# A change to a kernel

A Trainium2 kernel in raw Bass. Each change is traced through the code before it is run; then its result is given, and at the end why.

## The inputs

From the reference program:

~~~python
D_MODEL = 1024
BATCH = 1
SEQ = 512
DEPTH = 1
GLA_HEADS = 4
GLA_DK = 128
GLA_DV = 256
GLA_GATE_RANK = 16
GLA_GATE_NORM = 16.0
GLA_CHUNK = 64
SWA_HEADS = 16
SWA_KV_HEADS = 4
SWA_HEAD_DIM = 64
SWA_WINDOW = 128
SWA_BLOCK = 128
ROPE_THETA = 500000.0
ROPE_DIM = SWA_HEAD_DIM // 4
PEER_HEADS = 8
PEER_NKEYS = 128
PEER_EXPERTS = PEER_NKEYS * PEER_NKEYS
PEER_QDIM = 256
PEER_TOPK = 16
PEER_TOKEN_BLOCK = 128
NORM_EPS = 1e-6
GLA_KW = GLA_HEADS * GLA_DK
GLA_VW = GLA_HEADS * GLA_DV
SWA_QW = SWA_HEADS * SWA_HEAD_DIM
SWA_KVW = SWA_KV_HEADS * SWA_HEAD_DIM
IN_SPLITS = (GLA_KW, GLA_KW, GLA_VW, GLA_VW, GLA_GATE_RANK, SWA_QW, SWA_KVW, SWA_KVW, D_MODEL, D_MODEL)
IN_WIDTH = sum(IN_SPLITS)
IN_SPLIT_POINTS = tuple(int(v) for v in np.cumsum(IN_SPLITS)[:-1])
DEPTH_2 = 2
N_MIXERS = 2
GDN_K_HEADS = 8
GDN_V_HEADS = 16
GDN_HEAD_K = 128
GDN_HEAD_V = 128
GDN_CONV = 4
GDN_CHUNK = 64
GDN_QK = GDN_K_HEADS * GDN_HEAD_K
GDN_V = GDN_V_HEADS * GDN_HEAD_V
SC_CONV = 3
def setup_inputs(seed=0):
    out = dict(first_inputs(seed))
    for name, value in second_inputs(seed + 1).items():
        if name != "x":
            out[name + "_2"] = value
    return out
def setup_inputs(seed=0):
    import zlib
    import numpy as np
    out = dict(_drawn_inputs(seed))
    spreads = {}
    factors = {'gla_norm_g': 4.431,
     'q_norm_g': 8.0,
     'k_norm_g': 8.0,
     'attn_sinks': 8.0,
     'norm_ffn_g': 8.0}
    for name, (base, spread) in spreads.items():
        noise = np.random.default_rng([zlib.crc32(name.encode()), seed]).standard_normal(out[name].shape)
        drawn = base * np.exp(spread * noise) if base else spread * noise
        out[name] = __import__('jax').numpy.asarray(drawn.astype(out[name].dtype))
    for name, factor in factors.items():
        out[name] = (out[name] * factor).astype(out[name].dtype)
    return out
~~~

## The kernel

This version passes the check below. Parts that the changes do not touch are left out, as marked.

~~~python
from contextlib import ExitStack
import numpy as np
import concourse.bass as bass
from concourse import mybir
F32 = mybir.dt.float32
F32R = mybir.dt.float32r
U32 = mybir.dt.uint32
ALU = mybir.AluOpType
ACT = mybir.ActivationFunctionType
AX_X = mybir.AxisListType.X
P = 128
T = 512
NT = T // P
D = 1024
KD = D // P
EPS = 1e-6
C = 64
NCH = T // C
GLA_H, GLA_DK, GLA_DV, GLA_R = 4, 128, 256, 16
GLA_COLS = 2 * GLA_DK + 2 * GLA_DV
SWA_H, SWA_KV, HD = 16, 4, 64
GRP = SWA_H // SWA_KV
SWA_COLS = (GRP + 2) * HD
ROPE_HALF = 8
PEER_H, PEER_K, NKEYS = 8, 16, 128
EB = 4
# ... lines 27 to 46 left out
class Phase:
# ... lines 48 to 56 left out
    def sb(self, name, shape, dt=F32):
        return self.ctx.enter_context(self.nc.sbuf_tensor(f"{self.tag}_{name}", shape, dt))
    def psum(self, name="ps"):
        return self.ctx.enter_context(self.nc.psum_tensor(f"{self.tag}_{name}", [P, 8, 512], F32))
    def sem(self, name):
        self.sems.append(self.nc.alloc_semaphore(f"{self.tag}_{name}"))
        return self.sems[-1]
def norm_transposed(nc, tag, x, gain_dram, ident, hh, hl, load_from=None):
    with Phase(nc, tag) as ph:
# ... lines 66 to 72 left out
        gain_in, x_in, squared, mean_ok, root_ok, rstd_ok, scaled, turned, hi_ok, lo_ok = (
# ... lines 74 to 114 left out
def gla(nc, hh, hl, oa, ident, drams):
    w_dram, glr_dram, gk2_dram, bgk_dram, gain_dram, tri_dram, reset_dram = drams
    with Phase(nc, "gla") as ph:
        raw = ph.sb("raw", [P, KD, GLA_COLS])
        wh = ph.sb("wh", [P, KD, GLA_COLS], F32R)
        wl = ph.sb("wl", [P, KD, GLA_COLS], F32R)
# ... lines 121 to 156 left out
        glr_hi, glr_lo, glr_ok, glr_sb, gk_ok = (ph.sem(n) for n in ("glr_hi", "glr_lo", "glr_ok", "glr_sb", "gk_ok"))
        gate_v, gate_a, b_ok = ph.sem("gate_v"), ph.sem("gate_a"), ph.sem("b_ok")
        raw_in, w_hi, w_lo = ph.sem("raw_in"), ph.sem("w_hi"), ph.sem("w_lo")
        q_ok, k_ok, v_ok, r_ok = (ph.sem(n) for n in ("q_ok", "k_ok", "v_ok", "r_ok"))
        diff_ok, exp_ok, qk_scaled = ph.sem("diff_ok"), ph.sem("exp_ok"), ph.sem("qk_scaled")
        ke_turned, kend_ok, att_ok, attm_ok = (ph.sem(n) for n in ("ke_turned", "kend_ok", "att_ok", "attm_ok"))
        v_sb, r_sb, rg_ok = ph.sem("v_sb"), ph.sem("r_sb"), ph.sem("rg_ok")
        ds_ok, S_ok, o_ok, sq_ok, ms_ok, root_ok, rs_ok, og_ok = (
            ph.sem(n) for n in ("ds_ok", "S_ok", "o_ok", "sq_ok", "ms_ok", "root_ok", "rs_ok", "og_ok"))
        o_turned, oa_ok, oal_ok = ph.sem("o_turned"), ph.sem("oa_ok"), ph.sem("oal_ok")
# ... lines 167 to 171 left out
        with nc.Block() as block:
            @block.sync
            def _(sp):
                sp.dma_start(glr[:], glr_dram).then_inc(glr_in, 16)
                sp.dma_start(raw[:], w_dram[0]).then_inc(raw_in, 16)
# ... lines 177 to 179 left out
                def step(h):
                    sp.wait_ge(w_hi, h + 1)
                    sp.wait_ge(w_lo, h + 1)
                    sp.dma_start(raw[:], w_dram[h + 1]).then_inc(raw_in, 16)
# ... lines 184 to 186 left out
            def _(pool):
                pool.memset(wh[:].bitcast(F32)[:, :, 0:P], 0.0).then_inc(zeroed, 1)
                pool.memset(wl[:].bitcast(F32)[:, :, 0:P], 0.0).then_inc(zeroed, 1)
# ... lines 190 to 197 left out
            def _(act):
# ... lines 199 to 201 left out
                def split(h):
                    act.wait_ge(raw_in, 16 * (h + 1))
                    act.activation(wh[:], raw[:], ACT.Copy).then_inc(w_hi, 1)
# ... lines 205 to 245 left out
            def _(dve):
                def split(h):
                    dve.wait_ge(w_hi, h + 1)
                    dve.tensor_tensor(wl[:], raw[:], wh[:].bitcast(F32), ALU.subtract).then_inc(w_lo, 1)
                dve.wait_ge(glr_hi, 1)
                dve.tensor_tensor(gl[:, :, 0:GLA_R], glr[:], gh[:, :, 0:GLA_R].bitcast(F32), ALU.subtract).then_inc(glr_lo, 1)
# ... lines 252 to 259 left out
                dve.tensor_tensor(za, za, z[:], ALU.subtract).then_inc(gate_v, 1)
# ... lines 261 to 263 left out
                dve.scalar_tensor_tensor(z[:], z[:], 0.0, za, ALU.min, ALU.subtract).then_inc(pre, 1)
# ... lines 265 to 276 left out
                def step(h):
                    after(dve, exp_ok, 5 * h)
                    dve.tensor_tensor(dref, b[:, h, :, :], b[:, h, :, C // 2:C // 2 + 1].broadcast_to([P, NCH, C]),
                                      ALU.subtract).then_inc(diff_ok, 1)
                    dve.tensor_tensor(dend, b[:, h, :, C - 1:C].broadcast_to([P, NCH, C]), b[:, h, :, :],
                                      ALU.subtract).then_inc(diff_ok, 1)
# ... lines 283 to 318 left out
                    for e in range(2):
                        dve.wait_ge(oa_ok, 2 * h + e + 1)
                        dve.tensor_tensor(oa[1][:, h * 2 + e, :], ps[:, 6 + e, :], oa[0][:, h * 2 + e, :].bitcast(F32),
                                          ALU.subtract).then_inc(oal_ok, 1)
                steps(dve, GLA_H, step)
            @block.tensor
            def _(pe):
# ... lines 326 to 335 left out
                def step(h):
                    pe.wait_ge(w_hi, h + 1)
                    pe.wait_ge(w_lo, h + 1)
                    after(pe, S_ok, h * NS)
                    for bank, col, sem in ((0, 0, q_ok), (1, P, k_ok)):
# ... lines 341 to 343 left out
                        last.then_inc(sem, 1)
                    for bank, col, sem in ((2, 2 * P, v_ok), (4, 2 * P + GLA_DV, r_ok)):
# ... lines 346 to 353 left out
                        last.then_inc(sem, 1)
# ... lines 355 to 384 left out
def swa_heads(nc, hh, hl, qT, kT, v, ident, drams):
    w_dram, qg_dram, kg_dram, cos_dram, sin_dram = drams
    NH = GRP + 1
    with Phase(nc, "sh") as ph:
        raw = ph.sb("raw", [P, KD, SWA_COLS])
        wh = [ph.sb(f"wh{i}", [P, KD, SWA_COLS], F32R) for i in range(2)]
        wl = [ph.sb(f"wl{i}", [P, KD, SWA_COLS], F32R) for i in range(2)]
# ... lines 392 to 402 left out
        (small_in, raw_in, w_hi, w_lo, proj, sq_ok, pj_ok, v_ok, ss_ok, ms_ok, root_ok, rs_ok, normed, gained, r1, roped,
         dup, turned, qk_sb) = (ph.sem(n) for n in names)
# ... lines 405 to 408 left out
        with nc.Block() as block:
            @block.sync
            def _(sp):
                sp.dma_start(raw[:], w_dram[0]).then_inc(raw_in, 16)
# ... lines 413 to 417 left out
                for h in range(1, SWA_KV):
                    sp.wait_ge(w_hi, h)
                    sp.wait_ge(w_lo, h)
                    sp.dma_start(raw[:], w_dram[h]).then_inc(raw_in, 16)
            @block.scalar
            def _(act):
                def split(h):
                    act.wait_ge(raw_in, 16 * (h + 1))
                    if h >= 2:
                        act.wait_ge(proj, (h - 1) * NT)
                    act.activation(wh[h % 2][:], raw[:], ACT.Copy).then_inc(w_hi, 1)
# ... lines 429 to 451 left out
            def _(pool):
                for h in range(1, SWA_KV):
                    pool.wait_ge(w_hi, h + 1)
                    pool.tensor_tensor(wl[h % 2][:], raw[:], wh[h % 2][:].bitcast(F32), ALU.subtract).then_inc(w_lo, 1)
            @block.vector
            def _(dve):
                dve.wait_ge(w_hi, 1)
                dve.tensor_tensor(wl[0][:], raw[:], wh[0][:].bitcast(F32), ALU.subtract).then_inc(w_lo, 1)
# ... lines 460 to 486 left out
            def _(pe):
                def project(h):
                    pe.wait_ge(w_hi, h + 1)
                    pe.wait_ge(w_lo, h + 1)
# ... lines 491 to 508 left out
def swa_attend(nc, qT, kT, v, ob, ident, drams):
# ... lines 510 to 513 left out
    with Phase(nc, "swa") as ph:
# ... lines 515 to 521 left out
        (small_in, scored, masked, mx_ok, m_ok, negm, sd_ok, exp_ok, se_ok, dn_ok, rd_ok, p_ok, p_turned, pT_ok, pv_ok,
         ob_hi, ob_lo) = (ph.sem(n) for n in names.split())
        def sight(u):
            return slice(0, W) if u % NT else slice(P, W)
        with nc.Block() as block:
# ... lines 527 to 568 left out
            def _(dve):
                def soft(u):
# ... lines 571 to 584 left out
                    dve.tensor_tensor(sd[:, u, :], sinks[:, h, :], m[:, u, :], ALU.subtract).then_inc(sd_ok, 1)
# ... lines 586 to 639 left out
def merge(nc, hh, hl, oa, ob, mt, w_dram):
    with Phase(nc, "mrg") as ph:
        raw = [ph.sb(f"raw{u}", [P, 2, KD, P]) for u in range(2)]
        wh = [ph.sb(f"wh{u}", [P, 2, KD, P], F32R) for u in range(2)]
        wl = [ph.sb(f"wl{u}", [P, 2, KD, P], F32R) for u in range(2)]
# ... lines 645 to 648 left out
        raw_in, w_hi, w_lo, gemm, sig_ok, prod, sum_ok, mt_hi, mt_lo = (
            [ph.sem(f"{n}{u}") for u in range(2)] for n in
            ("raw_in", "w_hi", "w_lo", "gemm", "sig_ok", "prod", "sum_ok", "mt_hi", "mt_lo"))
        sum_ok, mt_hi, mt_lo = sum_ok[0], mt_hi[0], mt_lo[0]
        with nc.Block() as block:
            @block.sync
            def _(sp):
                def step(j):
                    for u in range(2):
                        after(sp, w_hi[u], j)
                        after(sp, w_lo[u], j)
                        sp.dma_start(raw[u][:], w_dram[j, u]).then_inc(raw_in[u], 16)
                steps(sp, KD, step)
            @block.scalar
            def _(act):
                def split(j, u):
                    act.wait_ge(raw_in[u], 16 * (j + 1))
                    after(act, gemm[u], 2 * j)
                    act.activation(wh[u][:], raw[u][:], ACT.Copy).then_inc(w_hi[u], 1)
# ... lines 668 to 680 left out
            def _(dve):
                def split(j, u):
                    dve.wait_ge(w_hi[u], j + 1)
                    dve.tensor_tensor(wl[u][:], raw[u][:], wh[u][:].bitcast(F32), ALU.subtract).then_inc(w_lo[u], 1)
                def step(j):
# ... lines 686 to 695 left out
                    dve.tensor_tensor(mt[1][:, j, :], mv[:], mt[0][:, j, :].bitcast(F32), ALU.subtract).then_inc(mt_lo, 1)
# ... lines 697 to 700 left out
            def _(pe):
                def step(j):
                    for u, branch in ((0, oa), (1, ob)):
                        pe.wait_ge(w_hi[u], j + 1)
                        pe.wait_ge(w_lo[u], j + 1)
                        after(pe, prod[u], j)
                        for half, moving in ((0, (hh, hl)), (1, branch)):
                            for k in range(KD):
                                last = mm3(pe, ps[:, 2 * u + half, :], (wh[u][:, half, k, :], wl[u][:, half, k, :]),
                                           (moving[0][:, k, :], moving[1][:, k, :]), k == 0, k == KD - 1)
                            last.then_inc(gemm[u], 1)
                steps(pe, KD, step)
def out_projection(nc, tag, src, kt, w_dram, res_dram, x, store, post_gain=None):
    CB = 256
    NB = D // CB
    with Phase(nc, tag) as ph:
        raw = ph.sb("raw", [P, kt, CB])
        wh = [ph.sb(f"wh{u}", [P, kt, CB], F32R) for u in range(2)]
# ... lines 719 to 724 stand in the diff
        if post_gain is not None:
            gain = ph.sb("gain", [P, D])
            res = flat(raw[:]).rearrange("p (n d) -> p n d", n=NT)
            junk = wh[0][:].rearrange("p a b -> p (a b)").rearrange("p (n d) -> p n d", n=NT)
        with nc.Block() as block:
            @block.sync
            def _(sp):
                for blk in range(NB):
# ... lines 733 to 739 stand in the diff
                    sp.dma_start(gain[:], post_gain.partition_broadcast(P)).then_inc(gain_in, 16)
                    sp.wait_ge(w_hi, NB)
                    sp.wait_ge(w_lo, NB)
                    sp.dma_start(res, res_dram.rearrange("(n p) d -> p n d", p=P)).then_inc(res_in, 16)
                for n in range(NT):
                    sp.wait_ge(x_ok, n + 1 if post_gain is not None else (NB - 1) * NT + n + 1)
                    sp.dma_start(store[n * P:(n + 1) * P, :], x[:, n, :]).then_inc(stored, 16)
                sp.wait_ge(stored, 16 * NT)
# ... lines 748 to 757 stand in the diff
                        act.wait_ge(y_ok, (NB - 1) * NT + n + 1)
                        act.activation(junk[:, n, :], x[:, n, :], ACT.Square, accum_out=ss[:, n:n + 1]).then_inc(sq_ok, 1)
                    act.wait_ge(ms_ok, 1)
                    act.activation(rt[:], ms[:], ACT.Sqrt).then_inc(root_ok, 1)
# ... lines 762 to 770 stand in the diff
                    dve.wait_ge(res_in, 16)
                for blk in range(NB):
                    for n in range(NT):
                        dve.wait_ge(gemm, blk * NT + n + 1)
                        cols = slice(blk * CB, (blk + 1) * CB)
                        bank = ps[:, blk % 2 * 4 + n, 0:CB]
                        if post_gain is None:
                            dve.tensor_tensor(x[:, n, cols], bank, x[:, n, cols], ALU.add).then_inc(x_ok, 1)
                        else:
                            dve.tensor_copy(x[:, n, cols], bank).then_inc(y_ok, 1)
                    if blk + 2 < NB:
                        split(blk + 2)
# ... lines 783 to 788 left out
                    dve.wait_ge(gain_in, 16)
                    for n in range(NT):
                        dve.scalar_tensor_tensor(x[:, n, :], x[:, n, :], rs[:, n:n + 1], gain[:], ALU.mult,
                                                 ALU.mult).then_inc(scaled, 1)
                    dve.wait_ge(res_in, 16)
                    for n in range(NT):
                        dve.wait_ge(scaled, n + 1)
                        dve.tensor_tensor(x[:, n, :], x[:, n, :], res[:, n, :], ALU.add).then_inc(x_ok, 1)
            @block.tensor
# ... lines 798 to 810 stand in the diff
def route(nc, hh, hl, iT, jT, gT, ident, drams):
    w_dram, keys_dram, iota_dram = drams
    K2 = PEER_K * PEER_K
    LOW = -3.4e38
    with Phase(nc, "rt") as ph:
        raw = ph.sb("raw", [P, KD, 2 * P])
        wh = ph.sb("wh", [P, KD, 2 * P], F32R)
        wl = ph.sb("wl", [P, KD, 2 * P], F32R)
        keys = ph.sb("keys", [P, 2, NKEYS])
        iota = ph.sb("iota", [P, NKEYS])
# ... lines 821 to 830 left out
        part = ph.sb("part", [P, 2, NT, PEER_K], U32)
# ... lines 832 to 840 left out
        names = ("small_in raw_in keys_in w_hi w_lo qp_ok qp_sb scored s0_ok m1 x1 r1 m2 x2 idf_ok cand_ok "
                 "cm1 cr1 cm2 cx part_ok partf_ok eq_ok hot_ok pick_ok sub_ok ex_ok den_ok rden_ok gate_ok turned out_ok").split()
        (small_in, raw_in, keys_in, w_hi, w_lo, qp_ok, qp_sb, scored, s0_ok, m1, x1, r1, m2, x2, idf_ok, cand_ok,
         cm1, cr1, cm2, cx, part_ok, partf_ok, eq_ok, hot_ok, pick_ok, sub_ok, ex_ok, den_ok, rden_ok, gate_ok,
         turned, out_ok) = (ph.sem(n) for n in names)
# ... lines 846 to 849 left out
        with nc.Block() as block:
            @block.sync
            def _(sp):
                sp.dma_start(raw[:], w_dram[0]).then_inc(raw_in, 16)
                sp.dma_start(keys[:], keys_dram[0]).then_inc(keys_in, 16)
                sp.dma_start(iota[:], iota_dram).then_inc(small_in, 16)
                with sp.Fori(0, PEER_H - 1) as h:
                    sp.wait_ge(w_hi, h + 1)
                    sp.wait_ge(w_lo, h + 1)
                    sp.dma_start(raw[:], w_dram[h + 1]).then_inc(raw_in, 16)
# ... lines 860 to 862 left out
            def _(act):
                def split(h):
                    act.wait_ge(raw_in, 16 * (h + 1))
                    act.activation(wh[:], raw[:], ACT.Copy).then_inc(w_hi, 1)
# ... lines 867 to 889 left out
            def _(pool):
                def step(h):
                    if h is not PEER_H - 1:
                        pool.wait_ge(w_hi, h + 2)
                        pool.tensor_tensor(wl[:], raw[:], wh[:].bitcast(F32), ALU.subtract).then_inc(w_lo, 1)
# ... lines 895 to 904 left out
            def _(dve):
                dve.wait_ge(w_hi, 1)
                dve.tensor_tensor(wl[:], raw[:], wh[:].bitcast(F32), ALU.subtract).then_inc(w_lo, 1)
# ... lines 908 to 913 left out
                def step(h):
# ... lines 915 to 933 left out
                    dve.tensor_copy(tick[:], iota[:, 0:1])
# ... lines 935 to 937 left out
                    if not (isinstance(h, int) and h == 0):
# ... lines 939 to 942 left out
                    dve.tensor_copy(tick[:], iota[:, 0:1])
# ... lines 944 to 948 left out
                    dve.tensor_copy(tick[:], iota[:, 0:1])
# ... lines 950 to 954 left out
                    dve.tensor_copy(tick[:], iota[:, 0:1])
# ... lines 956 to 960 left out
                    dve.tensor_tensor(sub[:], best[:], best[:, :, 0:1].broadcast_to([P, NT, PEER_K]),
                                      ALU.subtract).then_inc(sub_ok, 1)
                    dve.tensor_copy(tick[:], iota[:, 0:1])
# ... lines 964 to 967 left out
                    dve.tensor_scalar(part[:, 0, :, :], pos[:], 4, None, ALU.logical_shift_right)
                    dve.tensor_scalar(part[:, 1, :, :], pos[:], 15, None, ALU.bitwise_and).then_inc(part_ok, 1)
                    dve.wait_ge(part_ok, h + 1)
                    dve.tensor_copy(partf[:], part[:]).then_inc(partf_ok, 1)
                    dve.wait_ge(partf_ok, h + 1)
                    dve.wait_ge(idf_ok, h + 1)
                    for p in range(2):
                        last = dve.tensor_tensor(hot[p][:], partf[:, p, :, :].unsqueeze(3).broadcast_to(grid),
                                                 iota[:, 0:PEER_K].unsqueeze(1).unsqueeze(1).broadcast_to(grid), ALU.is_equal)
# ... lines 977 to 987 left out
            def _(pe):
                def step(h):
                    pe.wait_ge(w_hi, h + 1)
                    pe.wait_ge(w_lo, h + 1)
                    for p in range(2):
                        for k in range(KD):
                            last = mm3(pe, ps[:, p, :], (wh[:, k, p * P:(p + 1) * P], wl[:, k, p * P:(p + 1) * P]),
                                       (hh[:, k, :], hl[:, k, :]), k == 0, k == KD - 1)
# ... lines 996 to 998 left out
                    after(pe, s0_ok, h)
                    for n, p in pairs:
                        last = pe.matmul(bank(n, p), qp[:, p, n * P:(n + 1) * P], keys[:, p, :], start=True, stop=True)
                    last.then_inc(scored, 1)
                steps(pe, PEER_H, step)
                pe.wait_ge(gate_ok, PEER_H)
                pe.wait_ge(pick_ok, PEER_H)
                for i in range(3):
# ... lines 1007 to 1013 stand in the diff
    PER = GT // (2 * Q)
    with Phase(nc, "gm") as ph:
        iota = ph.sb("iota", [P, NKEYS])
        first = [ph.sb(f"first{u}", [P, Q, NKEYS]) for u in range(2)]
        second = [ph.sb(f"second{u}", [P, Q, NKEYS]) for u in range(2)]
        turn = ph.sb("turn", [P, 2])
        zero = ph.sb("zero", [P, 2 * Q])
        cols = ph.sb("cols", [P, 2 * Q])
        stage = [ph.sb("stage0", [P, NKEYS, GT]), last_stage]
        ps = ph.psum()
        zero_ok, iota_in, cols_ok = ph.sem("zero_ok"), ph.sem("iota_in"), ph.sem("cols_ok")
        rows_ok, pooled, built, staged = ([ph.sem(f"{n}{u}") for u in range(2)]
                                          for n in ("rows_ok", "pooled", "built", "staged"))
        groups = range(T // GT)
        def group_steps(eng, g, body):
            if g == 0:
                body(0, 0)
            with eng.Fori(0 if g else 1, PER) as q:
                body(g * PER + q, q)
        with nc.Block() as block:
# ... lines 1034 to 1039 stand in the diff
                    sp.dma_start(g_dram[g], stage[g % 2][:]).then_inc(stored[g % 2], 16)
                sp.wait_ge(stored[0], 16 * len(groups) // 2)
            @block.gpsimd
            def _(pool):
                pool.memset(zero[:], 0.0).then_inc(zero_ok, 1)
                pool.wait_ge(zero_ok, 1)
                pool.wait_ge(iota_in, 16)
                def body(it, q):
                    after(pool, pooled[1], it)
                    pool.tensor_tensor(cols[:], jT[:, bass.ds(it * (2 * Q), 2 * Q)], zero[:], ALU.add).then_inc(cols_ok, 1)
                    pool.wait_ge(cols_ok, it + 1)
                    for u in range(2):
                        after(pool, built[u], it)
                        pool.tensor_tensor(turn[:, u:u + 1], zero[:, 0:1], zero[:, 0:1], ALU.add)
                        for m in range(POOLED[u]):
                            last = pool.tensor_scalar(second[u][:, m, :], iota[:], cols[:, u * Q + m:u * Q + m + 1], None,
# ... lines 1056 to 1060 left out
            def _(dve):
                dve.wait_ge(iota_in, 16)
                def body(it, q):
                    for u in range(2):
                        after(dve, built[u], it)
                        for m in range(Q):
                            t = it * (2 * Q) + (u * Q + m)
                            last = dve.tensor_scalar(first[u][:, m, :], iota[:], iT[:, bass.ds(t, 1)],
                                                     gT[:, bass.ds(t, 1)], ALU.is_equal, ALU.mult)
                            if m >= POOLED[u]:
                                last = dve.tensor_scalar(second[u][:, m, :], iota[:], jT[:, bass.ds(t, 1)], None,
# ... lines 1072 to 1088 left out
            @block.scalar
            def _(act):
                for g in groups:
                    if g >= 2:
                        act.wait_ge(stored[g % 2], 16 * (g // 2))
                    def body(it, q):
                        for u in range(2):
                            act.wait_ge(built[u], it + 1)
# ... lines 1097 to 1105 stand in the diff
        vl = ph.sb("vl", [P, EB, D], F32R)
        region = flat(last_stage[:])
        v_raw = region[:, 0:EB * D].rearrange("p (e d) -> p e d", e=EB)
        act_h, w, gate0, gate1 = (region[:, EB * D + i * EB * T:EB * D + (i + 1) * EB * T] for i in range(4))
        act_h, w = (r.rearrange("p (e t) -> p e t", e=EB) for r in (act_h, w))
        gate = [r.rearrange("p (g e t) -> p g e t", g=T // P, e=EB) for r in (gate0, gate1)]
        GATES = 16 * (T // P) // 2
# ... lines 1113 to 1120 stand in the diff
            return i is PAIRS - 1 and r == 1
        with nc.Block() as block:
            @block.sync
            def _(sp):
                def step(i):
                    for r in range(2):
# ... lines 1127 to 1133 stand in the diff
                        else:
                            sp.wait_ge(w_ok, (b - 1) * EB)
                        sp.dma_start(gate[r], g_dram[:, :, bass.ds(b * EB, EB), :].rearrange("g j i t -> j g (i t)")
                                     ).then_inc(g_in[r], 16)
                        after(sp, v_hi, b)
                        after(sp, v_lo, b)
                        sp.dma_start(v_raw, v_dram[b]).then_inc(v_in, 16)
                        if isinstance(b, int) and b == 0:
                            sp.dma_start(x, load.rearrange("(n p) d -> p n d", p=P)).then_inc(x_in, 16)
                steps(sp, PAIRS, step)
                for n in range(NT):
                    sp.wait_ge(added, (NEB - 1) * 8 + 2 * n + 2)
                    sp.dma_start(store[n * P:(n + 1) * P, :], x[:, n, :]).then_inc(stored, 16)
                sp.wait_ge(stored, 16 * NT)
            @block.scalar
            def _(act):
                def split_u(b):
                    act.wait_ge(u_in, 16 * (b + 1))
                    act.activation(uh[:], u_raw[:], ACT.Copy).then_inc(u_hi, 1)
                def split_v(b):
                    act.wait_ge(v_in, 16 * (b + 1))
                    act.activation(vh[:], v_raw, ACT.Copy).then_inc(v_hi, 1)
                split_u(0)
                def step(i):
                    for r in range(2):
                        b = i * 2 + r
                        if isinstance(b, int) and b == 0:
                            act.wait_ge(gates_stored, GATES)
                        after(act, w_ok, b * EB)
                        for e in range(EB + 1):
                            if e < EB:
                                act.wait_ge(hid, b * EB + e + 1)
                                act.activation(act_h[:, e, :], ps[:, 4 * r + e, :], ACT.Gelu).then_inc(gelu_ok, 1)
                            if e:
                                act.wait_ge(w_ok, b * EB + e)
                                if e == 1:
                                    after(act, outp, b * 8)
                                act.activation(whi[:, e - 1, :], w[:, e - 1, :], ACT.Copy).then_inc(w_hi, 1)
                        if isinstance(b, int) and b == 0:
                            split_v(0)
                        if not is_last(i, r):
                            split_u(b + 1)
                            act.wait_ge(outp, b * 8 + 8)
# ... lines 1177 to 1179 left out
            def _(dve):
                def split_u(b):
                    dve.wait_ge(u_hi, b + 1)
                    dve.tensor_tensor(ul[:], u_raw[:], uh[:].bitcast(F32), ALU.subtract).then_inc(u_lo, 1)
                def split_v(b):
                    dve.wait_ge(v_hi, b + 1)
                    dve.tensor_tensor(vl[:], v_raw, vh[:].bitcast(F32), ALU.subtract).then_inc(v_lo, 1)
                split_u(0)
                def step(i):
                    for r in range(2):
                        b = i * 2 + r
                        dve.wait_ge(g_in[r], 16 * (i + 1))
                        after(dve, w_hi, b * EB)
                        for e in range(EB):
                            dve.wait_ge(gelu_ok, b * EB + e + 1)
                            dve.tensor_tensor(w[:, e, :].rearrange("p (a b) -> p a b", a=T // P),
                                              act_h[:, e, :].rearrange("p (a b) -> p a b", a=T // P),
                                              gate[r][:, :, e, :], ALU.mult).then_inc(w_ok, 1)
                            dve.wait_ge(w_hi, b * EB + e + 1)
                            dve.tensor_tensor(wlo[:, e, :], w[:, e, :], whi[:, e, :].bitcast(F32),
                                              ALU.subtract).then_inc(w_lo, 1)
                        if isinstance(b, int) and b == 0:
                            split_v(0)
                            dve.wait_ge(x_in, 16)
                        if not is_last(i, r):
                            split_u(b + 1)
                        for o in range(8):
                            dve.wait_ge(outp, b * 8 + o + 1)
                            n, half = o // 2, o % 2
                            after(dve, added, b * 8)
                            dve.tensor_tensor(x[:, n, half * 512:(half + 1) * 512],
                                              ps[:, (4 * (1 - r) + o) % 8, :],
                                              x[:, n, half * 512:(half + 1) * 512], ALU.add).then_inc(added, 1)
# ... lines 1213 to 1216 left out
            def _(pe):
                def step(i):
                    for r in range(2):
                        b = i * 2 + r
                        pe.wait_ge(u_hi, b + 1)
                        pe.wait_ge(u_lo, b + 1)
                        for e in range(EB):
                            if e == 0:
                                if isinstance(b, int):
                                    after(pe, added, max(b * 8 - 4, 0))
                                else:
                                    pe.wait_ge(added, b * 8 - 4)
# ... lines 1229 to 1232 left out
                            last.then_inc(hid, 1)
                        pe.wait_ge(v_hi, b + 1)
                        pe.wait_ge(v_lo, b + 1)
                        after(pe, added, b * 8)
                        for turn in range(2):
                            if turn == 1:
                                pe.wait_ge(gelu_ok, b * EB + EB)
                            for first, some in ((True, range(EB - 1)), (False, range(EB - 1, EB))):
                                for o in range(4 * turn, 4 * turn + 4):
                                    n, half = o // 2, o % 2
                                    for e in some:
                                        if turn == 0 and o == 0:
                                            pe.wait_ge(w_lo, b * EB + e + 1)
# ... lines 1246 to 1249 left out
                                    if not first:
                                        last.then_inc(outp, 1)
                steps(pe, PAIRS, step)
def gdn(nc, hh, hl, ot, ident, g_dram, sd_dram, drams):
    w_dram, b_dram, a_dram, conv_dram, alog_dram, dt_dram, gain_dram, reset_dram, masks_dram = drams
    KH, VH, NL = GDN_KH, GDN_VH, 6
    with Phase(nc, "gdn") as ph:
        raw = ph.sb("raw", [P, KD, 2 * P])
# ... lines 1258 to 1267 left out
        be = ph.sb("be", [P, NT, 2])
# ... lines 1269 to 1306 left out
        s = {n: ph.sem(n) for n in names}
# ... lines 1308 to 1312 left out
        as_ok, y_mm, y_ok, u_mm_lv, t_mm_lv, u_up, t_up = (
            [ph.sem(f"{n}{half}") for half in range(2)]
# ... lines 1315 to 1332 left out
        with nc.Block() as block:
            @block.sync
            def _(sp):
# ... lines 1336 to 1344 left out
                sp.dma_start(raw[:], w_dram[0, 0]).then_inc(raw_in, 16)
                sp.wait_ge(row_v, 6)
                sp.dma_start(g_dram, grow_).then_inc(stored, 16)
                sp.wait_ge(row_a, 7)
                sp.dma_start(sd_dram, sdrow).then_inc(stored, 16)
                sp.wait_ge(stored, 32)
                def values_and_gates(h):
                    sp.wait_ge(a_hi, 2 * h + 1)
                    sp.wait_ge(a_lo, 2 * h + 1)
                    sp.dma_start(raw[:], w_dram[h, 1]).then_inc(raw_in, 16)
                    sp.wait_ge(b_hi, h + 1)
                    sp.wait_ge(b_lo, h + 1)
                    sp.dma_start(raw[:], w_dram[h, 2]).then_inc(raw_in, 16)
                values_and_gates(0)
                def step(h):
                    after(sp, normed, h)
                    sp.dma_start(gz[:].rearrange("p (a b) -> p a b", a=2),
                                 g_dram[bass.ds(h * 2, 2), :].partition_broadcast(P)).then_inc(g_in, 16)
                    after(sp, S_ok, h * (NCH - 1))
                    sp.dma_start(sdec[:], sd_dram[bass.ds(h * 2, 2), :].partition_broadcast(P)).then_inc(g_in, 16)
                    if h is not last_h:
                        sp.wait_ge(a_hi, 2 * h + 2)
                        sp.wait_ge(a_lo, 2 * h + 2)
                        sp.dma_start(raw[:], w_dram[h + 1, 0]).then_inc(raw_in, 16)
# ... lines 1369 to 1371 left out
            def _(pool):
# ... lines 1373 to 1375 left out
                def low(w, hi_ok, lo_done, count):
                    pool.wait_ge(hi_ok, count)
                    pool.tensor_tensor(w[1][:], raw[:], w[0][:].bitcast(F32), ALU.subtract).then_inc(lo_done, 1)
# ... lines 1379 to 1395 left out
            def _(act):
# ... lines 1397 to 1413 left out
                def split_qk(h):
                    act.wait_ge(raw_in, 48 * h + 16)
                    act.activation(wa[0][:], raw[:], ACT.Copy).then_inc(a_hi, 1)
                def split_v(h):
                    act.wait_ge(raw_in, 48 * h + 32)
                    act.activation(wb[0][:], raw[:], ACT.Copy).then_inc(b_hi, 1)
                def split_z(h):
                    act.wait_ge(qk_ok, h + 1)
                    act.wait_ge(raw_in, 48 * h + 48)
# ... lines 1423 to 1438 left out
                def step(h):
# ... lines 1440 to 1478 left out
                    for n in range(NT):
                        act.wait_ge(o_ok, h * NT + n + 1)
                        for c in range(2):
                            part = slice(c * C, (c + 1) * C)
# ... lines 1483 to 1506 left out
            def _(dve):
                dve.wait_ge(pre_w, 2)
                dve.tensor_tensor(wa[1][:, :, 0:VH], raw[:, :, 0:VH], wa[0][:, :, 0:VH].bitcast(F32), ALU.subtract).then_inc(pre_lo, 1)
                dve.tensor_tensor(wb[1][:, :, 0:VH], raw[:, :, P:P + VH], wb[0][:, :, 0:VH].bitcast(F32), ALU.subtract).then_inc(pre_lo, 1)
# ... lines 1511 to 1515 left out
                dve.tensor_tensor(erow, erow, yrow, ALU.subtract).then_inc(row_v, 1)
# ... lines 1517 to 1526 left out
                dve.tensor_tensor(dlrow.rearrange("p (c w) -> p c w", c=NCH), g3[:, :, C - 1:C].broadcast_to([VH, NCH, C]),
                                  g3, ALU.subtract).then_inc(row_v, 1)
# ... lines 1529 to 1547 left out
                def step(h):
# ... lines 1549 to 1554 left out
                    dve.tensor_tensor(dd[:], per(g_c), grow, ALU.subtract).then_inc(dd_ok, 1)
# ... lines 1556 to 1585 left out
                    dve.tensor_tensor(Tm, ident[:].unsqueeze(1).unsqueeze(1).broadcast_to(full), As,
                                      ALU.subtract).then_inc(t_ok, 1)
# ... lines 1588 to 1593 left out
                    for lv in range(1, NL):
# ... lines 1595 to 1600 left out
                        for half in range(2):
                            dve.wait_ge(u_mm_lv[half], base)
                            dve.tensor_tensor(halved(U, half), halved(U, half), halved(two(2), half),
                                              ALU.subtract).then_inc(u_up[half], 1)
                        for half in range(2):
                            if lv < NL - 1:
                                dve.wait_ge(t_mm_lv[half], h * (NL - 2) + lv)
                                dve.tensor_tensor(halved(Tm, half), halved(Tm, half), halved(two(6), half),
                                                  ALU.subtract).then_inc(t_up[half], 1)
# ... lines 1610 to 1612 left out
                    for i in range(NCH):
                        n, part = i // 2, slice((i % 2) * C, (i % 2 + 1) * C)
                        if i >= 5:
                            next(ahead, None)
                        if i == 0:
                            dve.wait_ge(qd_turned, h + 1)
                            dve.tensor_copy(vn[part, n, :, :], u[part, n, :, :]).then_inc(vn_ok, 1)
                        else:
                            dve.wait_ge(vp_ok, h * NS + i)
                            dve.tensor_tensor(vn[part, n, :, :], u[part, n, :, :],
                                              ps[part, 4, 0:2 * P].rearrange("p (a w) -> p a w", a=2),
                                              ALU.subtract).then_inc(vn_ok, 1)
# ... lines 1625 to 1653 left out
                    dve.tensor_tensor(ot[1][:, bass.ds(2 * h, 2), :], ps[:, 6:8, :],
                                      ot[0][:, bass.ds(2 * h, 2), :].bitcast(F32), ALU.subtract).then_inc(lo_ok, 1)
                steps(dve, KH, step)
            @block.tensor
            def _(pe):
# ... lines 1659 to 1670 left out
                def project(h):
                    for bank, w, col, done in ((0, wa, 0, None), (1, wa, P, qk_ok), (2, wb, 0, None), (3, wb, P, v_ok)):
# ... lines 1673 to 1678 left out
                        for k in range(KD):
                            last = mm3(pe, ps[:, bank, :], (w[0][:, k, col:col + P], w[1][:, k, col:col + P]),
                                       (hh[:, k, :], hl[:, k, :]), k == 0, k == KD - 1)
                            if k == KD - 1 and done is not None:
                                last.then_inc(done, 1)
# ... lines 1684 to 1700 left out
                def step(h):
# ... lines 1702 to 1767 left out
                    for i in range(NCH):
                        n, part = i // 2, slice((i % 2) * C, (i % 2 + 1) * C)
# ... lines 1770 to 1805 left out
def short_conv(nc, hh, hl, ot, drams):
    w_dram, conv_dram = drams
    N = SC_TILES
    with Phase(nc, "sc") as ph:
        raw = [ph.sb(f"raw{i}", [P, KD, 2 * P]) for i in range(2)]
        wh = [ph.sb(f"wh{i}", [P, KD, 2 * P], F32R) for i in range(2)]
        wl = [ph.sb(f"wl{i}", [P, KD, 2 * P], F32R) for i in range(2)]
# ... lines 1813 to 1820 left out
        conv_in, zeroed, cg_ok, cu_ok, tap, sz_ok, y_ok, yz_ok, hi_ok, lo_ok = (
            ph.sem(n) for n in ("conv_in", "zeroed", "cg_ok", "cu_ok", "tap", "sz_ok", "y_ok", "yz_ok", "hi_ok", "lo_ok"))
        raw_in, w_hi, w_lo, gemm = ([ph.sem(f"{n}{i}") for i in range(2)] for n in ("raw_in", "w_hi", "w_lo", "gemm"))
        with nc.Block() as block:
            @block.sync
            def _(sp):
                sp.dma_start(conv[:], conv_dram).then_inc(conv_in, 16)
                def step(j):
                    for i in range(2):
                        after(sp, w_hi[i], j)
                        after(sp, w_lo[i], j)
                        sp.dma_start(raw[i][:], w_dram[j, i]).then_inc(raw_in[i], 16)
                steps(sp, N, step)
            @block.scalar
            def _(act):
                def split(j, i):
                    act.wait_ge(raw_in[i], 16 * (j + 1))
                    after(act, gemm[i], 2 * j)
                    act.activation(wh[i][:], raw[i][:], ACT.Copy).then_inc(w_hi[i], 1)
# ... lines 1840 to 1856 left out
            def _(dve):
                def split(j, i):
                    dve.wait_ge(w_hi[i], j + 1)
                    dve.tensor_tensor(wl[i][:], raw[i][:], wh[i][:].bitcast(F32), ALU.subtract).then_inc(w_lo[i], 1)
                def step(j):
# ... lines 1862 to 1879 left out
                    dve.tensor_tensor(ot[1][:, j, :], yz[:], ot[0][:, j, :].bitcast(F32), ALU.subtract).then_inc(lo_ok, 1)
# ... lines 1881 to 1887 left out
            def _(pe):
                def step(j):
                    for i in range(2):
                        pe.wait_ge(w_hi[i], j + 1)
                        pe.wait_ge(w_lo[i], j + 1)
                        after(pe, (cu_ok, y_ok)[i], j)
                        for half in range(2):
                            for k in range(KD):
                                cols = slice(half * P, (half + 1) * P)
                                last = mm3(pe, ps[:, 2 * i + half, :], (wh[i][:, k, cols], wl[i][:, k, cols]),
                                           (hh[:, k, :], hl[:, k, :]), k == 0, k == KD - 1)
                            last.then_inc(gemm[i], 1)
                steps(pe, N, step)
def second_block(nc, sb, ident, hh, hl, a, x2_dram, grow_dram, sd_dram, x3_dram, out):
    with ExitStack() as o:
        ot = (sb("oth", [P, 2 * KD, T], F32R, o), sb("otl", [P, 2 * KD, T], F32R, o))
        gdn(nc, hh, hl, ot, ident, grow_dram, sd_dram,
            [a[n] for n in ("gdn_w", "gdn_b", "gdn_a", "gdn_conv", "a_log", "dt_bias", "gdn_gain", "reset", "gdn_masks")])
        xo = sb("x3", [P, NT, D], F32, o)
        out_projection(nc, "go", ot, 2 * KD, a["gdn_wo"], x2_dram, xo, x3_dram, a["post_gain0"])
        norm_transposed(nc, "n4", xo, a["pre_gain1"], ident, hh, hl)
        short_conv(nc, hh, hl, ot, (a["sc_w"], a["sc_conv"]))
        out_projection(nc, "so", ot, 2 * KD, a["sc_wo"], x3_dram, xo, out, a["post_gain1"])
def program(nc, a, out):
    x1_dram = nc.dram_tensor("x1_scratch", (T, D), F32, kind="Internal").ap()
    x2_dram = nc.dram_tensor("x2_scratch", (T, D), F32, kind="Internal").ap()
# ... lines 1914 to 1916 left out
    g_dram = nc.dram_tensor("gate_scratch", (T // P, NKEYS, NKEYS, P), F32, kind="Internal").ap()
    with ExitStack() as top:
        def sb(name, shape, dt=F32, ctx=top):
            return ctx.enter_context(nc.sbuf_tensor(name, shape, dt))
        ident = sb("ident", [P, P])
        hh = sb("hh", [P, KD, T], F32R)
        hl = sb("hl", [P, KD, T], F32R)
# ... lines 1924 to 1929 left out
        with nc.sbuf_tensor("x_in", [P, NT, D], F32) as x:
            norm_transposed(nc, "n1", x, a["mix_gain"], ident, hh, hl, load_from=a["x"])
        with ExitStack() as mix:
            oa = (sb("oah", [P, KD, T], F32R, mix), sb("oal", [P, KD, T], F32R, mix))
            gla(nc, hh, hl, oa, ident, [a[n] for n in ("gla_w", "glr_w", "gk2", "bgk", "gla_gain", "tri", "reset")])
            ob = (sb("obh", [P, KD, T], F32R, mix), sb("obl", [P, KD, T], F32R, mix))
            with ExitStack() as sw:
# ... lines 1937 to 1939 left out
                swa_heads(nc, hh, hl, qT, kT, v, ident, [a[n] for n in ("swa_w", "qg", "kg", "cos", "sin")])
                swa_attend(nc, qT, kT, v, ob, ident, (a["mask"], a["sinks"]))
            mt = (sb("mth", [P, KD, T], F32R, mix), sb("mtl", [P, KD, T], F32R, mix))
            merge(nc, hh, hl, oa, ob, mt, a["mrg_w"])
            with ExitStack() as o:
                xo = sb("xo", [P, NT, D], F32, o)
                out_projection(nc, "wo", mt, KD, a["wo_w"], a["x"], xo, x1_dram)
        with ExitStack() as peer:
            with nc.sbuf_tensor("x_ffn", [P, NT, D], F32) as x:
                norm_transposed(nc, "n2", x, a["ffn_gain"], ident, hh, hl, load_from=x1_dram)
# ... lines 1950 to 1961 stand in the diff
def finish(r):
    return r.reshape(1, T, D)
def columns(v):
    return v.reshape(-1, P).T
def k_major(w, cols):
    return w[:, cols].reshape(-1, P, len(cols)).transpose(1, 0, 2)
def laid_out(i):
    ar = np.arange
# ... lines 1970 to 2000 left out
    a["iota"] = np.tile(ar(NKEYS, dtype=np.float32), (P, 1))
    a["u_w"] = i["peer_u"][0].reshape(NEB, EB * P, KD, P).transpose(0, 3, 2, 1)
    a["v_w"] = i["peer_v"][0].reshape(NEB, EB, P, D).transpose(0, 2, 1, 3)
# ... lines 2004 to 2041 left out
~~~

## The check

Each version is built for the chip and then run in the instruction-level simulator with its race detector on. The run must end, and the outputs must be finite and agree with the reference within bounds. A version can fail by a data race, a semaphore race, a deadlock, NaN or inf, wrong values, a read of memory that it has not written, or a refusal by the build. The simulator fills memory that was never written with NaN and refuses most reads of bytes that still belong to an earlier tile. The race detector takes semaphore waits and drains, with what follows from them, as order. Queue order serves between TensorE's matmuls and transposes, except in the row-tile case below; on another engine it does not order a compute instruction's write after an earlier compute instruction's read, whatever the distance. It also counts as data races, when nothing orders them, two engines on one PSUM bank and 32-partition quadrant, reads included; two matmuls from different row tiles of one tiling mode into one bank and quadrant; and two Pool instructions in which different Q7 cores both read or both write the same 16 partitions, the cores being counted from each operand's start partition. A wait on an engine's compute instruction covers its earlier compute instructions. Most reads of SBUF or PSUM bytes last written under another tensor's name are refused, padding included.

## Change 1, to the kernel above

~~~diff
--- before.py
+++ after.py
@@ -719,6 +719,10 @@
         wl = [ph.sb(f"wl{u}", [P, kt, CB], F32R) for u in range(2)]
         ss, ms, rt, rs = (ph.sb(n, [P, NT]) for n in ("ss", "ms", "rt", "rs"))
         ps = ph.psum()
+        STEP = kt // 4
+        def parts(blk):
+            return [slice(i, i + STEP) for i in range(0, kt, STEP)] if blk == 0 else [slice(0, kt)]
+        first_in, first_hi, first_lo = (ph.sem(n) for n in ("first_in", "first_hi", "first_lo"))
         names = "res_in gain_in raw_in w_hi w_lo gemm y_ok sq_ok ms_ok root_ok rs_ok scaled gained x_ok stored".split()
         (res_in, gain_in, raw_in, w_hi, w_lo, gemm, y_ok, sq_ok, ms_ok, root_ok, rs_ok, scaled, gained, x_ok,
          stored) = (ph.sem(n) for n in names)
@@ -733,7 +737,8 @@
                     if blk:
                         sp.wait_ge(w_hi, blk)
                         sp.wait_ge(w_lo, blk)
-                    sp.dma_start(raw[:], w_dram[blk]).then_inc(raw_in, 16)
+                    for part in parts(blk):
+                        sp.dma_start(raw[:, part, :], w_dram[blk][:, part, :]).then_inc(raw_in if blk else first_in, 16)
                     if blk == 0 and post_gain is None:
                         sp.dma_start(x[:], res_dram.rearrange("(n p) d -> p n d", p=P)).then_inc(res_in, 16)
                 if post_gain is not None:
@@ -748,10 +753,15 @@
             @block.scalar
             def _(act):
                 for blk in range(NB):
-                    act.wait_ge(raw_in, 16 * (blk + 1))
+                    if blk:
+                        act.wait_ge(raw_in, 16 * blk)
                     if blk >= 2:
                         act.wait_ge(gemm, (blk - 1) * NT)
-                    act.activation(wh[blk % 2][:], raw[:], ACT.Copy).then_inc(w_hi, 1)
+                    for q, part in enumerate(parts(blk)):
+                        if blk == 0:
+                            act.wait_ge(first_in, 16 * (q + 1))
+                        done = w_hi if part.stop == kt else first_hi
+                        act.activation(wh[blk % 2][:, part, :], raw[:, part, :], ACT.Copy).then_inc(done, 1)
                 if post_gain is not None:
                     act.wait_ge(gemm, (NB - 1) * NT)
                     for n in range(NT):
@@ -762,9 +772,14 @@
             @block.vector
             def _(dve):
                 def split(blk):
-                    dve.wait_ge(w_hi, blk + 1)
-                    dve.tensor_tensor(wl[blk % 2][:], raw[:], wh[blk % 2][:].bitcast(F32),
-                                      ALU.subtract).then_inc(w_lo, 1)
+                    for q, part in enumerate(parts(blk)):
+                        if part.stop == kt:
+                            dve.wait_ge(w_hi, blk + 1)
+                        else:
+                            dve.wait_ge(first_hi, q + 1)
+                        done = w_lo if part.stop == kt else first_lo
+                        dve.tensor_tensor(wl[blk % 2][:, part, :], raw[:, part, :], wh[blk % 2][:, part, :].bitcast(F32),
+                                          ALU.subtract).then_inc(done, 1)
                 split(0)
                 split(1)
                 if post_gain is None:
@@ -798,13 +813,21 @@
             def _(pe):
                 read = y_ok if post_gain is not None else x_ok
                 for blk in range(NB):
-                    pe.wait_ge(w_hi, blk + 1)
-                    pe.wait_ge(w_lo, blk + 1)
+                    if blk:
+                        pe.wait_ge(w_hi, blk + 1)
+                        pe.wait_ge(w_lo, blk + 1)
                     if blk >= 2:
                         pe.wait_ge(read, (blk - 1) * NT)
                     for n in range(NT):
                         rows = slice(n * P, (n + 1) * P)
                         for k in range(kt):
+                            if blk == 0 and n == 0 and k % STEP == 0:
+                                if k + STEP < kt:
+                                    pe.wait_ge(first_hi, k // STEP + 1)
+                                    pe.wait_ge(first_lo, k // STEP + 1)
+                                else:
+                                    pe.wait_ge(w_hi, 1)
+                                    pe.wait_ge(w_lo, 1)
                             last = mm3(pe, ps[:, blk % 2 * 4 + n, 0:CB], (src[0][:, k, rows], src[1][:, k, rows]),
                                        (wh[blk % 2][:, k, :], wl[blk % 2][:, k, :]), k == 0, k == kt - 1)
                         last.then_inc(gemm, 1)
@@ -1007,7 +1030,7 @@
                     for n in range(NT):
                         last = pe.transpose(ps[:, i, n * P:(n + 1) * P], nat[i][:, n, :], ident[:])
                     last.then_inc(turned, 1)
-def gate_matrix(nc, iT, jT, gT, iota_dram, g_dram, last_stage, stored):
+def gate_matrix(nc, iT, jT, gT, iota_dram, g_dram, last_stage, stored, u_raw, u_dram, u_in):
     GT = P
     Q = 4
     POOLED = (1, 2)
@@ -1034,6 +1057,7 @@
             @block.sync
             def _(sp):
                 sp.dma_start(iota[:], iota_dram).then_inc(iota_in, 16)
+                sp.dma_start(u_raw[:], u_dram[0]).then_inc(u_in, 16)
                 for g in groups:
                     for u in range(2):
                         sp.wait_ge(staged[u], (g + 1) * PER)
@@ -1097,9 +1121,8 @@
                             act.activation(stage[g % 2][:, :, bass.ds(q * (2 * Q) + u * Q, Q)],
                                            ps[:, u, :].rearrange("p (m i) -> p i m", m=Q), ACT.Copy).then_inc(staged[u], 1)
                     group_steps(act, g, body)
-def experts(nc, hh, hl, x, u_dram, v_dram, g_dram, load, store, last_stage, gates_stored):
+def experts(nc, hh, hl, x, u_dram, v_dram, g_dram, load, store, last_stage, gates_stored, u_raw, u_in):
     with Phase(nc, "ex") as ph:
-        u_raw = ph.sb("u_raw", [P, KD, EB * P])
         uh = ph.sb("uh", [P, KD, EB * P], F32R)
         ul = ph.sb("ul", [P, KD, EB * P], F32R)
         vh = ph.sb("vh", [P, EB, D], F32R)
@@ -1113,8 +1136,8 @@
         whi = ph.sb("whi", [P, EB, T], F32R)
         wlo = ph.sb("wlo", [P, EB, T], F32R)
         ps = ph.psum()
-        names = "x_in u_in v_in u_hi u_lo v_hi v_lo hid gelu_ok w_ok w_hi w_lo outp added stored".split()
-        (x_in, u_in, v_in, u_hi, u_lo, v_hi, v_lo, hid, gelu_ok, w_ok, w_hi, w_lo, outp, added, stored) = (ph.sem(n) for n in names)
+        names = "x_in v_in u_hi u_lo v_hi v_lo hid gelu_ok w_ok w_hi w_lo outp added stored".split()
+        (x_in, v_in, u_hi, u_lo, v_hi, v_lo, hid, gelu_ok, w_ok, w_hi, w_lo, outp, added, stored) = (ph.sem(n) for n in names)
         g_in = [ph.sem(f"g_in{i}") for i in range(2)]
         PAIRS = NEB // 2
         def is_last(i, r):
@@ -1127,7 +1150,8 @@
                         b = i * 2 + r
                         after(sp, u_hi, b)
                         after(sp, u_lo, b)
-                        sp.dma_start(u_raw[:], u_dram[b]).then_inc(u_in, 16)
+                        if not (isinstance(b, int) and b == 0):
+                            sp.dma_start(u_raw[:], u_dram[b]).then_inc(u_in, 16)
                         if isinstance(i, int) and i == 0:
                             if r == 0:
                                 sp.wait_ge(gates_stored, GATES)
@@ -1950,12 +1974,15 @@
             gx = peer.enter_context(Phase(nc, "gx"))
             last_stage = gx.sb("last_stage", [P, NKEYS, P])
             x = flat(last_stage[:])[:, NKEYS * P - NT * D:NKEYS * P].rearrange("p (n d) -> p n d", n=NT)
+            u_raw, u_in = gx.sb("u_raw", [P, KD, EB * P]), gx.sem("u_in")
             gates_stored = [gx.sem(f"stored{u}") for u in range(2)]
             with ExitStack() as rt:
                 iT, jT, gT = (sb(n, [P, T], F32, rt) for n in ("iT", "jT", "gT"))
                 route(nc, hh, hl, iT, jT, gT, ident, (a["pq_w"], a["keys"], a["iota"]))
-                gate_matrix(nc, iT, jT, gT, a["iota"], g_dram, last_stage, gates_stored)
-            experts(nc, hh, hl, x, a["u_w"], a["v_w"], g_dram, x1_dram, x2_dram, last_stage, gates_stored[1])
+                gate_matrix(nc, iT, jT, gT, a["iota"], g_dram, last_stage, gates_stored,
+                            u_raw, a["u_w"], u_in)
+            experts(nc, hh, hl, x, a["u_w"], a["v_w"], g_dram, x1_dram, x2_dram, last_stage,
+                    gates_stored[1], u_raw, u_in)
             norm_transposed(nc, "n3", x, a["pre_gain0"], ident, hh, hl)
         second_block(nc, sb, ident, hh, hl, a, x2_dram, grow_dram, sd_dram, x3_dram, out)
 OUT = ("out", (T, D))
~~~

### Trace

1. The diff, in order.
 - out_projection setup: adds `STEP = kt // 4`, `parts(blk)`, and semaphores `first_in`, `first_hi`, `first_lo`.
 - SP: block 0's load of `raw` becomes four DMAs on `first_in`. Later blocks stay on `raw_in`.
 - ACT: block 0's split becomes four activations. The first three increment `first_hi` and the last increments `w_hi`. The `raw_in` threshold becomes `16 * blk`.
 - DVE: `split(0)` becomes four subtractions on `first_lo` and `w_lo`.
 - PE: block 0 waits piece by piece inside `n == 0`.
 - gate_matrix: takes `u_raw`, `u_dram`, `u_in` and issues the first `u_raw` load.
 - experts: loses its own `u_raw` and `u_in`, and skips the DMA for b == 0.
 - program: `u_raw` and `u_in` are made in phase `gx`.

2. Shapes of the pieces. With kt = 8 ("wo"), STEP = 2 and the slices are 0:2, 2:4, 4:6, 6:8. With kt = 16 ("go", "so"), STEP = 4 and the slices are 0:4, 4:8, 8:12, 12:16. Only the last slice has `part.stop == kt`. For blk > 0 there is one slice 0:kt, so `done` is `w_hi` or `w_lo`. After block 0, `w_hi` = 1, `first_hi` = 3, `w_lo` = 1 and `first_lo` = 3. The destination `raw[:, part, :]` and the source `w_dram[blk][:, part, :]` have equal shapes, with 128 partitions outermost and contiguous runs per partition of 2 KiB (kt = 8) or 4 KiB (kt = 16). They are legal DMA operands on SP.

3. Later blocks on `raw_in`. The blk 1 load brings it to 16, and ACT waits for `16 * 1`. Blk 2 gives 32 and blk 3 gives 48, matching `16 * blk`. The load of blk 1 follows `sp.wait_ge(w_hi, 1)`, which needs all four ACT pieces done, so only one `raw_in` DMA is in flight at a time. These counts hold.

4. Can blk 1's load overwrite `raw` while the DVE reads piece 2? SP waits `w_lo` >= 1, and that comes from DVE's last piece. A wait on an engine's compute instruction covers its earlier compute instructions, so the three `first_lo` subtractions are covered too. The question ends there.

5. PE for block 0, kt = 8. At k = 0 it waits `first_hi` >= 1 and `first_lo` >= 1. At k = 2 the thresholds are 2, at k = 4 they are 3, and at k = 6 the test `6 + 2 < 8` is false, so the waits are `w_hi` and `w_lo` >= 1. With kt = 16 the same happens at k = 0, 4, 8, 12. Rows n = 1..3 need no wait because n = 0 ended after the last piece. Each `first_hi` increment comes from one in-order ACT instruction, so value q + 1 denotes piece q. The same holds for `first_lo` on DVE. The accumulation is start at k = 0 and stop at k = kt - 1, as before. At blk 2, ACT's wait `gemm` >= NT still guards `wh[0]`. DVE's write of `wl[0]` follows `w_hi` >= 3, which follows that ACT wait.

6. `first_in` needs the same question: does the value 16 denote piece 0? SP runs
 `for part in parts(blk): sp.dma_start(raw[:, part, :], ...).then_inc(raw_in if blk else first_in, 16)`
 with no wait between the four DMAs. All four can be in flight, and all increment `first_in`, which ends at 64. ACT waits `act.wait_ge(first_in, 16 * (q + 1))`, so 16, 32, 48, 64, and reads piece q after each.

7. What makes up the 16? The Trainium skill's page on DMA says that each participating SDMA engine posts its own +1 when its share lands, and that two DMAs in flight on one semaphore can satisfy "wait sem ≥ 16·(k+1)" before DMA k has fully landed. Here each piece has 128 partitions outermost, so k = 16. Engines 0 to 7 may post for pieces 0 and 1 while engines 8 to 15 have posted nothing. The count is then 16, yet half of piece 0's partitions have not landed. Engine 15 could lag with 16 reached in other mixtures as well.

8. Does issue on one SP queue restore an order? Completion is not FIFO per issuing engine, by the same page, so the wait for 16 can be met by increments of pieces 0, 1, 2 or 3. Only the wait for 64 is unambiguous, and the waits for 16, 32 and 48 are not. Nothing else orders ACT's first activation after piece 0's DMA. The DVE and PE waits hang off ACT, so they add nothing. The printed code elsewhere uses either one load in flight per semaphore (merge's `raw_in[u]` gated by `w_hi[u]` and `w_lo[u]`) or a wait on the full total (`sp.wait_ge(stored, 16 * NT)`). Neither shape closes this one.

9. The consequence is a wait that different increments can meet. It would also make ACT's read of `raw[:, 0:2, :]` unordered against the DMA write. The semaphore ambiguity is the cause, and it is present on every schedule since the four issues have no gate.

10. The remaining hunks: `u_raw`. Its 8 * 512 * 4 = 16 KiB now lives through route and gate_matrix. In gate_matrix the printed tensors are hh and hl 32 KiB, last_stage 64, stage0 64, u_raw 16, first and second 8, iT, jT and gT 6, with small ones about 1, so near 191 KiB of about 208. Route's full total cannot be formed, but it lacks stage0's 64 KiB. In experts the sum is unchanged, since the tensor only changed owner.

11. Who writes `u_raw` before experts reads it? gate_matrix's `sp.dma_start(u_raw[:], u_dram[0]).then_inc(u_in, 16)` does, under the same tensor name. ACT's `split_u(0)` waits `u_in` >= 16. At b = 1, SP waits `u_hi` >= 1 and `u_lo` >= 1 before loading, so `u_in` goes 16, 32, 48 with one DMA in flight. DVE's `split_u(0)` waits `u_hi` >= 1, which follows ACT's wait. `u_in` belongs to `gx`, which outlives both phases, as `gates_stored` does. In the hardware loop b is not an int, so the DMA is issued. At i = 0, b = 1 is an int other than 0 and is issued as well. Nothing else in gate_matrix touches `u_raw`, and no fault appears here.

12. Weighing. The `u_raw` move, the piece counts and the buffer reuse hold. The split load in out_projection, first met in "wo", puts four ungated DMAs on `first_in` with intermediate waits. The likeliest report is a semaphore race on that wait. A data race on `raw` is second, since it follows from the same ambiguity. A pass would need the detector to treat DMAs of one queue as completing in order, which the chip's rules deny.

Verdict before the run: it fails with a semaphore race (chance of passing: 11 in 100).

### Result

The version failed with a semaphore race.

~~~text
SemaphoreRace: Activation (I-3688) waits for semaphore $101 wo_first_in >= 16, which can be met by SP (I-3662) (incremented it to 16) and also by SP (I-3665) (incremented it to 64): on hardware the wait may pass after either.
~~~

## Trying a fix

Steps 6 to 8 found this fault. Semaphore $101, `wo_first_in`, gets all four ungated block-0 loads; Activation's wait for 16 (I-3688) can be met after SP's I-3662, which reached 16, or I-3665, which reached 64. Each piece needs its own completion count.

~~~diff
--- before.py
+++ after.py
@@ -723,5 +723,6 @@
         def parts(blk):
             return [slice(i, i + STEP) for i in range(0, kt, STEP)] if blk == 0 else [slice(0, kt)]
-        first_in, first_hi, first_lo = (ph.sem(n) for n in ("first_in", "first_hi", "first_lo"))
+        first_in = [ph.sem(f"first_in{q}") for q in range(4)]
+        first_hi, first_lo = (ph.sem(n) for n in ("first_hi", "first_lo"))
         names = "res_in gain_in raw_in w_hi w_lo gemm y_ok sq_ok ms_ok root_ok rs_ok scaled gained x_ok stored".split()
         (res_in, gain_in, raw_in, w_hi, w_lo, gemm, y_ok, sq_ok, ms_ok, root_ok, rs_ok, scaled, gained, x_ok,
@@ -738,6 +739,6 @@
                         sp.wait_ge(w_hi, blk)
                         sp.wait_ge(w_lo, blk)
-                    for part in parts(blk):
-                        sp.dma_start(raw[:, part, :], w_dram[blk][:, part, :]).then_inc(raw_in if blk else first_in, 16)
+                    for q, part in enumerate(parts(blk)):
+                        sp.dma_start(raw[:, part, :], w_dram[blk][:, part, :]).then_inc(raw_in if blk else first_in[q], 16)
                     if blk == 0 and post_gain is None:
                         sp.dma_start(x[:], res_dram.rearrange("(n p) d -> p n d", p=P)).then_inc(res_in, 16)
@@ -760,5 +761,5 @@
                     for q, part in enumerate(parts(blk)):
                         if blk == 0:
-                            act.wait_ge(first_in, 16 * (q + 1))
+                            act.wait_ge(first_in[q], 16)
                         done = w_hi if part.stop == kt else first_hi
                         act.activation(wh[blk % 2][:, part, :], raw[:, part, :], ACT.Copy).then_inc(done, 1)
~~~

Each `first_in[q]` receives one DMA, so its 16 can only mean that piece q landed, and the four loads may stay in flight. Three more semaphores per out_projection phase make 21 there, which should fit. The compute counts are in order on one engine, and `u_in` has one load in flight at a time. The remaining risk is a fault that the first message hid in "go", "so" or the left-out lines. Chance of passing: 91 in 100.

The patched version passed the check.

The pass confirms that one semaphore per piece removes the reported race, and that the piece counts and the moved `u_raw` load stand in the simulator; the patched version was not run on a chip. The patch cures the fault: each wait for 16 on `first_in[q]` counts one DMA. It adds no wait, keeps all four loads in flight and every part of the change, and costs three more semaphores in each out_projection phase.

## Why change 1 failed

The Trainium skill's page on DMA gives the rule: a DMA's semaphore counts engines that finish independently, so with several DMAs in flight on one semaphore only the full total says that a given one of them has landed. Before the change, block 0 was one DMA on `raw_in`, and each later load waited for `w_hi` and `w_lo`, so one load at a time was in flight on it. A chip would be harmed, because ACT could copy stale bytes of `raw` into `wh[0]`.

The trace in hindsight. The verdict before the run was right, and steps 6 to 8 decided it. The data race on `raw` that step 9 derives has the same cause and was not the one reported; the separate semaphores remove it as well. The pass of the patched version, which keeps the reuse of `raw`, also bears out step 4 in the simulator. The space estimate in step 10 rested partly on left-out lines, as did the layout of `w_dram` in step 2.

To carry over. When one load is split into several DMAs so that a consumer can start on the first piece, check whether they share a semaphore while in flight: any wait below the full total does not say which piece has landed, even on one queue.
